# A change to a kernel

A Trainium2 kernel in Tile. Each change is traced through the code before it is run; then its result is given, and at the end why.

## The inputs

From the reference program:

~~~python
D_MODEL = 1024
BATCH = 1
SEQ = 512
DEPTH = 2
CHUNK = 64
NORM_EPS = 1e-6
FFN_HALF = 0.5
D_FF = 2816
A_HEAD_DIM = 64
A_WIDTH = D_MODEL // 2
A_HEADS = A_WIDTH // A_HEAD_DIM
W_LORA = 64
A_LORA = 64
G_LORA = 128
GN_EPS = 64e-5
A_PROJ = 3 * A_WIDTH + W_LORA + A_LORA + G_LORA
A_SPLITS = (A_WIDTH, 2 * A_WIDTH, 3 * A_WIDTH, 3 * A_WIDTH + W_LORA,
            3 * A_WIDTH + W_LORA + A_LORA)
B_WIDTH = D_MODEL // 2
B_BLOCKS = 8
B_BLOCK_DIM = B_WIDTH // B_BLOCKS
CONV_WIDTH = 4
LRU_C = 8.0
IN_PROJ = A_PROJ + 2 * B_WIDTH
C_HEAD_DIM = 64
C_HEADS = D_MODEL // C_HEAD_DIM
C_WIDTH = C_HEADS * C_HEAD_DIM
Q_BLOCK = 128
HEAD_DIM = 64
N_HEADS_A = 12
N_KV_A = 4
IDX_HEADS = 8
IDX_DIM = 64
IDX_ROPE_DIM = 32
TOPK_MAX = 256
DIL_PATTERNS = ((128, 1), (512, 4), (2048, 16))
HEADS_PER_DIL = 4
N_MEM_HEADS = 4
MEM_TOKENS = 256
D_FF_2 = ((8 * D_MODEL // 3 + 255) // 256) * 256
BLK = 128
ROPE_THETA = 10000.0
EPS = 1e-6
NEG = -1e30
A_IN = sum(A_SIZES)
B_IN = sum(B_SIZES)
def setup_inputs(seed=0):
    out = dict(first_inputs(seed))
    for name, value in second_inputs(seed + 1).items():
        if name != "x":
            out[name + "_2"] = value
    return out
def setup_inputs(seed=0):
    import zlib
    import numpy as np
    out = dict(_drawn_inputs(seed))
    spreads = {}
    factors = {'l0_k_k': 4.692,
     'l0_k_a': 3.303,
     'l0_lnx_b': 3.348,
     'l0_gate_a_b': 8.0,
     'l0_gate_x_b': 8.0,
     'l1_ffn1_post_g': 2.854,
     'l1_ffn2_post_g': 3.45,
     'l0_norm_mix_2': 6.44,
     'l0_norm_mem_2': 8.0,
     'l0_norm_ffn_2': 6.388,
     'l1_norm_mix_2': 8.0,
     'l1_norm_mem_2': 8.0,
     'l1_norm_ffn_2': 6.972}
    for name, (base, spread) in spreads.items():
        noise = np.random.default_rng([zlib.crc32(name.encode()), seed]).standard_normal(out[name].shape)
        drawn = base * np.exp(spread * noise) if base else spread * noise
        out[name] = __import__('jax').numpy.asarray(drawn.astype(out[name].dtype))
    for name, factor in factors.items():
        out[name] = (out[name] * factor).astype(out[name].dtype)
    return out
~~~

## The kernel

This version passes the check below. Parts that the changes do not touch are left out, as marked.

~~~python
import math
from contextlib import ExitStack, contextmanager
import numpy as np
import concourse.bass as bass
import concourse.bacc as bacc
import concourse.tile as tile
from concourse import mybir
from concourse.bass_utils import run_bass_kernel_spmd
F32 = mybir.dt.float32
F32R = mybir.dt.float32r
I32 = mybir.dt.int32
AF = mybir.ActivationFunctionType
ALU = mybir.AluOpType
AX = mybir.AxisListType.X
PSUM = bass.MemoryType.PSUM
T = 512
D = 1024
FF = 2816
NF = FF // 128
NH = NF // 2
BIG = -(2.0 ** 100)
SENT = -3.0e38
A_PAIRS = ((0, 3), (1, 4), (2, 5), (6, 9), (7, 10), (8, 11))
GAINS = (
# ... lines 25 to 30 left out
MIXVEC = ("l0_mu", "l0_w0", "l0_a0", "l0_k_k", "l0_k_a", "l0_r_k", "l0_lnx_g",
          "l0_lnx_b", "l0_conv_b", "l0_gate_a_b", "l0_gate_x_b", "l0_lambda")
def _tiles(w):
    k, m = w.shape
    return np.ascontiguousarray(w.reshape(k // 128, 128, m // 128, 128).transpose(2, 1, 0, 3))
def _cols(v):
    return v.reshape(-1, 128).T
# ... lines 38 to 40 left out
    parts, off = [], {}
    def put(name, a):
        off[name] = (sum(x.shape[1] for x in parts), a.shape[1])
        parts.append(np.ascontiguousarray(a, np.float32))
# ... lines 45 to 65 left out
        low = (t // s % 2 == 1) & (jj // s == t // s - 1)
        up = (jj // s % 2 == 1) & (t // s == jj // s - 1)
# ... lines 68 to 72 left out
CST, COFF, MIXC, PRED = _consts()
# ... lines 74 to 103 left out
    for k, n in (("a", "l0"), ("b", "l1")):
        o[k + "_w_mem"] = _tiles(g[n + "_w_mem_kv_2"])
        o[k + "_in"] = _tiles(g[n + "_w_gate_up_2"])
        o[k + "_out"] = _tiles(g[n + "_w_down_2"])
    o["cst"], o["mixc"], o["pred"] = CST, MIXC, PRED
    return o
class Net:
    AHEAD = 4
    SPLIT = 2
    SLOTS = {"X": 8, "xs": 16, "o": 8, "k": 5, "p": 13, "c0": 13, "c1": 13}
    BANKS = {"m": 2, "a0": 3, "a1": 3}
    def __init__(s, ctx, tc, a):
        s.tc, s.nc, s.a = tc, tc.nc, a
        pool = lambda name, bufs=1, **k: ctx.enter_context(tc.tile_pool(name=name, bufs=bufs, **k))
        s.kp, s.wp, s.cp = pool("const"), pool("weights"), pool("chunks")
        s.sp, s.ps = pool("small"), pool("psum", space=PSUM)
        s.items, s.raw, s.split_ = [], {}, {}
        nc = s.nc
        s.tag, s.at = "p", "a0"
        s.X = [s.c(tag="X") for _ in range(8)]
        for c in range(8):
            nc.sync.dma_start(s.X[c], a["xT"][c * 128:(c + 1) * 128, :])
        s.scratch = pool("scratch", space=bass.MemoryType.DRAM).tile([D, T], F32, name="scratch")
        nv = a["vec"].shape[1]
        s.vec = s.kp.tile([128, nv], F32, name="vec")
        nc.sync.dma_start(s.vec, a["vec"])
        cst = s.kp.tile([128, CST.shape[1]], F32, name="cst")
        nc.sync.dma_start(cst, a["cst"])
        s.k = {n: cst[:, o:o + w] for n, (o, w) in COFF.items()}
        s.voff, o = {}, 0
        for n in GAINS:
            s.voff[n] = o
            o += 8
        for n in MIXVEC:
            s.voff[n] = o
            o += 14 if n == "l0_mu" else 4
        s.voff["conv"] = o
        s.half = s.kp.tile([128, 8 * len(GAINS)], F32, name="half")
        nc.vector.tensor_scalar_mul(s.half, s.vec[:, :8 * len(GAINS)], 0.5)
        s.eps = s.kp.tile([128, 1], F32, name="eps")
        nc.vector.memset(s.eps, 1e-6)
        s.identr = s.kp.tile([128, 128], F32R, name="identr")
        nc.scalar.activation(s.identr, s.k["ident"], AF.Copy)
        s.strictr = s.kp.tile([128, 128], F32R, name="strictr")
        nc.scalar.activation(s.strictr, s.k["strict"], AF.Copy)
        s.flip = 0
    def c(s, dt=F32, wide=False, tag=None):
        tag = tag or s.tag
        t = s.cp.tile([128, 516], dt, tag=tag, name=tag, bufs=s.SLOTS[tag])
        return t if wide else t[:, :512]
    def small(s, cols, dt=F32):
        return s.sp.tile([128, 64], dt, tag="s" + s.tag, name="s" + s.tag, bufs=8)[:, :cols]
    def bank(s, tag=None):
        tag = tag or s.at
        return s.ps.tile([128, 512], F32, tag=tag, name=tag, bufs=s.BANKS[tag])
    @contextmanager
    def stream(s, i):
        old = s.tag, s.at
        s.tag, s.at = f"c{i % 2}", f"a{i % 2}"
        yield
        s.tag, s.at = old
    def v(s, name, j=0, half=False):
        o = s.voff[name] + j
        return (s.half if half else s.vec)[:, o:o + 1]
    def wjob(s, ap, fn):
        s.items.append((ap, fn))
    def job(s, fn):
        s.items.append((None, fn))
    def run(s):
        w = [it for it in s.items if it[0] is not None]
        dma = spl = k = 0
        for ap, fn in s.items:
# ... lines 176 to 178 left out
            while dma < len(w) and dma <= k + s.AHEAD:
                shape = list(w[dma][0].shape)
                t = s.wp.tile([128, 8, 128], F32, tag="raw", name="raw", bufs=3)[:, :shape[1], :shape[2]]
# ... lines 182 to 184 left out
            while spl < len(w) and spl <= k + s.SPLIT:
                t = s.raw.pop(spl)
                shape = list(t.shape)
                h, l = (s.wp.tile([128, 8, 128], F32R, tag=n, name=n, bufs=3)[:, :shape[1], :shape[2]]
# ... lines 189 to 194 left out
            k += 1
    def mm3(s, out, w, xs, start=True, stop=True):
        h, l = w
        n = len(xs)
        for c, (xh, xl) in enumerate(xs):
            s.nc.tensor.matmul(out, l[:, c, :], xh, start=start and c == 0, stop=False)
            s.nc.tensor.matmul(out, h[:, c, :], xl, start=False, stop=False)
            s.nc.tensor.matmul(out, h[:, c, :], xh, start=False, stop=stop and c == n - 1)
    def dot3(s, out, qs, ks, start=True, stop=True):
        (qh, ql), (kh, kl) = qs, ks
        s.nc.tensor.matmul(out, ql, kh, start=start, stop=False)
        s.nc.tensor.matmul(out, qh, kl, start=False, stop=False)
        s.nc.tensor.matmul(out, qh, kh, start=False, stop=stop)
    def lin(s, w, xs=None, n=T, bank="m"):
        o = s.bank(bank)
        m = w[0].shape[2]
        s.mm3(o[:m, :n], w, xs or s.xs)
        return o
    def hl(s, src, gain=None, cols=T, tags=(None, None)):
        h, l = (s.c(F32R, tag=t)[:, :cols] for t in tags)
        if gain is None:
            s.nc.scalar.activation(h, src, AF.Copy)
            s.nc.vector.tensor_sub(l, src, h)
        else:
            s.nc.scalar.activation(h, src, AF.Copy, scale=gain)
            s.nc.vector.scalar_tensor_tensor(l, src, gain, h, op0=ALU.mult, op1=ALU.subtract)
        return h, l
    def tables(s, name):
        return s.tc.keep_in_program_order(s.nc.scalar.preload_act_table_set(name)).ins
    def copy(s, out, src):
        s.flip ^= 1
        if s.flip:
            s.nc.scalar.activation(out, src, AF.Copy)
        else:
            s.nc.vector.tensor_copy(out, src)
    def sumsq(s, src, first, acc=None):
        if first:
            acc = s.c()
            s.nc.scalar.activation(acc, src, AF.Square)
            return acc
        q = s.c()
        s.nc.scalar.activation(q, src, AF.Square)
        s.nc.gpsimd.tensor_add(acc, acc, q)
        return acc
    def rstd(s, acc, n=T):
        b = s.bank()[:, :n]
        s.nc.tensor.matmul(b, s.k["mean"], acc, start=True, stop=True)
        q, r = s.c()[:, :n], s.c()[:, :n]
        s.nc.scalar.activation(q, b, AF.Sqrt, bias=s.eps)
        s.nc.vector.reciprocal(r, q)
        return r
    def enter(s, c, gain):
        if c == 0:
            s.xs_next = []
        if gain is not None:
            s.xs_next.append(s.hl(s.X[c], s.v(gain, c), tags=("xs", "xs")))
            if gain in s.SPILL:
                s.nc.sync.dma_start(s.scratch[128 * c:128 * c + 128, :], s.X[c])
        s.acc = s.sumsq(s.X[c], c == 0, getattr(s, "acc", None))
        if c == 7:
            s.xs, s.R = s.xs_next, None
    def norm(s):
        if s.R is None:
            s.R = s.rstd(s.acc)
        return s.R
    def begin(s, gain):
        def f():
            for c in range(8):
                s.enter(c, gain)
        s.job(f)
    SPILL = ("l0_mix_pre_g", "l0_norm_mix_2", "l1_norm_mix_2")
    def reload(s):
        s.X = [s.c(tag="X") for _ in range(8)]
        for c in range(8):
            s.nc.sync.dma_start(s.X[c], s.scratch[128 * c:128 * c + 128, :])
    def mixed(s, w, outs, nxt, post=None):
        xs = []
        def f():
            if nxt_spilled:
                s.reload()
            xs.extend(s.hl(o, tags=("xs", "xs")) for o in outs)
        nxt_spilled = s.gain in s.SPILL
        s.job(f)
        s.project([[(s.a[w], lambda: xs)]], nxt, post)(0)
    def project(s, parts, nxt, post=None, half=False):
        st = {}
        def out(pi, si, m):
            def f(*w):
                n = len(parts[pi])
                if si == 0:
                    st["o"] = s.bank(("m", "a0", "a1")[m % 3])
                o = st["o"]
                s.mm3(o, w, parts[pi][si][1](), si == 0, si == n - 1)
                if si < n - 1:
                    return
                last = pi == len(parts) - 1
                if post is None:
                    s.nc.vector.tensor_add(s.X[m], s.X[m], o)
                    if last:
                        s.enter(m, nxt)
                    return
                y = st.setdefault("y", {})
                if pi == 0:
                    y[m] = s.c(tag="o")
                    s.nc.scalar.activation(y[m], o, AF.Copy)
                else:
                    s.nc.vector.tensor_add(y[m], y[m], o)
                if last:
                    st["acc"] = s.sumsq(y[m], m == 0, st.get("acc"))
            return f
        def fin():
            r = s.rstd(st["acc"])
            for m in range(8):
                y = st["y"][m]
                s.nc.vector.scalar_tensor_tensor(y, y, s.v(post, m, half), r, op0=ALU.mult, op1=ALU.mult)
                (s.nc.gpsimd if m % 2 else s.nc.vector).tensor_add(s.X[m], s.X[m], y)
                s.enter(m, nxt)
        def emit(pi):
            for m in range(8):
                for si, (w, _) in enumerate(parts[pi]):
                    s.wjob(w[m], out(pi, si, m))
            if post is not None and pi == len(parts) - 1:
                s.job(fin)
        return emit
    def ffn(s, w_in, w_out, nxt, post=None):
        w_in, w_out = s.a[w_in], s.a[w_out]
        act, st = [], {}
        def gate(*w):
            st["g"] = s.lin(w)
            s.norm()
        def up(*w):
            o, nc = s.lin(w, bank=f"a{len(act) % 2}"), s.nc
            t1, t2, t3 = s.c(), s.c(), s.c()
            nc.vector.tensor_mul(t1, st["g"], s.R)
            nc.scalar.activation(t2, t1, AF.Silu)
            nc.vector.tensor_mul(t3, o, s.R)
            nc.vector.tensor_mul(t3, t3, t2)
            act.append(s.hl(t3, tags=("c0", "c1")))
        emit = s.project([[(w_out[:, :, a:b, :], lambda a=a, b=b: act[a:b]) for a, b in half]
                          for half in (((0, 6), (6, 11)), ((11, 17), (17, 22)))], nxt, post, True)
        for h in range(2):
            for j in range(h * NH, (h + 1) * NH):
                s.wjob(w_in[j], gate)
                s.wjob(w_in[NF + j], up)
            emit(h)
    def to_rows(s, src, n=4, tag=None):
        b, o = s.bank(), s.c(tag=tag)
        for i in range(n):
            s.nc.tensor.transpose(b[:, i * 128:(i + 1) * 128], src[:, i * 128:(i + 1) * 128], s.k["ident"])
        s.copy(o[:, :n * 128], b[:, :n * 128])
        return o.rearrange("p (n f) -> p n f", f=128)
    def turn(s, blocks):
        b, o = s.bank(), s.c()
        for i, x in enumerate(blocks):
            s.nc.tensor.transpose(b[:, i * 128:(i + 1) * 128], x, s.k["ident"])
        n = len(blocks) * 128
        s.copy(o[:, :n], b[:, :n])
        return o
    CAUSAL = [[(0, 0), (0, 2)], [(1, 0), (1, 2)], [(0, 3)], [(1, 3)], [(0, 1)], [(1, 1)]]
    def causal_scores(s, q, k, unit, strict=False):
        att = {}
# ... lines 356 to 366 left out
        return att
    def causal_values(s, att, v):
        lay = [[(0, 0, b) for b in range(4)], [(1, 0, b) for b in range(4)],
               [(0, 1, b) for b in (1, 2, 3)] + [(0, 3, 3)],
               [(1, 1, b) for b in (1, 2, 3)] + [(1, 3, 3)],
               [(0, 2, 2), (0, 2, 3), (1, 2, 2), (1, 2, 3)]]
        at = {}
# ... lines 374 to 379 left out
        for kb in range(4):
# ... lines 381 to 383 left out
        return o
    def stick(s, nxt):
        nc = s.nc
        w = s.a["l1_w_qkv"]
        outs, st = [], {}
        def unit(z, spans, n, att):
            e, sp, cu = s.c()[:, :n], s.c()[:, :n], s.c()[:, :n]
            nc.scalar.activation(e, z[:, :n], AF.Abs)
# ... lines 392 to 404 left out
        def q(*w):
            if s.R is None:
                s.R8 = s.c()
                nc.vector.tensor_scalar_mul(s.R8, s.norm(), 0.125)
                st["pre"] = s.tables("natural_log_exp_and_others")
            o, t = s.lin(w), s.c()
            nc.vector.tensor_mul(t, o, s.R8)
            st["q"] = s.hl(t)
        def k(*w):
            o, t = s.lin(w), s.c()
            nc.vector.tensor_mul(t, o, s.R)
            st["k"] = s.hl(t)
        def v(*w):
            o, t = s.lin(w), s.c()
            nc.vector.tensor_mul(t, o, s.R)
            with s.stream(len(outs)):
                vt = s.to_rows(t)
                att = s.causal_scores(st["q"], st["k"], unit, True)
                b = s.causal_values(att, vt)
            outs.append(s.c(tag="o"))
            nc.scalar.activation(outs[-1], b, AF.Copy)
# ... lines 426 to 430 left out
    def even(s, nxt):
        nc, a = s.nc, s.a
        w, outs, st = a["l0_w_in"], [None] * 8, {}
        CE = math.exp(-0.5)
        def setup():
# ... lines 436 to 449 left out
            st["eps"], st["spc"] = (s.sp.tile([128, 64], F32, tag="st", name="st", bufs=2)[:, :n] for n in (1, 4))
# ... lines 451 to 467 left out
        def shifted(o, j, tag=None):
            t, d = s.c(wide=True), s.c(tag=tag)
            nc.gpsimd.memset(t[:, 0:1], 0.0)
            nc.vector.tensor_mul(t[:, 1:513], o, s.norm())
            nc.gpsimd.tensor_sub(d, t[:, 0:512], t[:, 1:513])
            nc.vector.scalar_tensor_tensor(d, d, s.v("l0_mu", j), t[:, 1:513], op0=ALU.mult, op1=ALU.add)
            return d
        def lora(*wt):
            st["la"] = shifted(s.lin(wt), 12, "k")
            nc.scalar.activation(st["la"][0:64], st["la"][0:64], AF.Tanh)
        def glora(*wt):
            st["sg"] = shifted(s.lin(wt), 13, "k")
            nc.scalar.activation(st["sg"], st["sg"], AF.Sigmoid)
        def keep(name, j):
            def f(*wt):
                st[name] = shifted(s.lin(wt), j)
            return f
        def full(lhsT, rhs):
            b = s.bank()
            nc.tensor.matmul(b, lhsT, rhs, start=True, stop=True)
            return b
        def wkv(p):
            r, k, v = st["r"], st["k"], st["v"]
            sl = slice(128 * p, 128 * p + 128)
            low, up, upi, eye = st["mask"]
            sg, av = s.c(), s.c()
            nc.scalar.activation(sg, full(st["wa"][0:64, sl], st["la"][0:64]), AF.Sigmoid, bias=s.v("l0_w0", p))
            nc.scalar.activation(av, full(st["wa"][64:128, sl], st["la"][64:128]), AF.Sigmoid, bias=s.v("l0_a0", p))
            kk, q = s.c(), s.c()
            nc.vector.tensor_scalar_mul(kk, k, s.v("l0_k_k", p))
            nc.scalar.activation(q, kk, AF.Square)
            nc.scalar.activation(q, full(s.k["bones"], q), AF.Sqrt)
            nc.vector.tensor_scalar_max(q, q, 1e-12)
            nc.vector.reciprocal(q, q)
            nc.gpsimd.tensor_mul(kk, kk, q)
            cl, pin, pinv, pex = s.c(), s.c(), s.c(), s.c()
            nc.vector.tensor_tensor_scan(cl, st["reset"], sg, 0.0, ALU.mult, ALU.add)
            nc.scalar.activation(pin, cl, AF.Exp, scale=-CE)
            nc.scalar.activation(pinv, cl, AF.Exp, scale=CE)
            nc.gpsimd.tensor_sub(pex, cl, sg)
            nc.scalar.activation(pex, pex, AF.Exp, scale=-CE)
            pcs = s.small(8)
            nc.vector.tensor_copy(pcs, pin[:, 63::64])
            al, be, ka, rho, kp = s.c(), s.c(), s.c(), s.c(), s.c()
            nc.vector.tensor_mul(al, kk, pex)
            nc.gpsimd.tensor_mul(be, kk, av)
            nc.vector.scalar_tensor_tensor(be, be, -1.0, pinv, op0=ALU.mult, op1=ALU.mult)
            nc.vector.tensor_scalar(kp, av, -1.0, s.v("l0_k_a", p), op0=ALU.add, op1=ALU.mult)
            nc.vector.scalar_tensor_tensor(kp, kp, 1.0, k, op0=ALU.add, op1=ALU.mult)
            nc.gpsimd.tensor_mul(ka, kp, pinv)
            nc.gpsimd.tensor_mul(rho, r, pin)
            bon = s.c()
            nc.vector.scalar_tensor_tensor(bon, r, s.v("l0_r_k", p), kp, op0=ALU.mult, op1=ALU.mult)
            b = full(s.k["bones"], bon)
            nc.vector.tensor_mul(bon, v, b)
            alr, ber, kar, vr = (s.to_rows(x) for x in (al, be, ka, v))
            blk = lambda x, h, c: x[64 * h:64 * h + 64, 64 * c:64 * c + 64]
            u = lambda x, e, h, cp: x[64 * e:64 * e + 64, 256 * h + 64 * cp:256 * h + 64 * cp + 64]
            row = lambda x, e, h, cp: x[64 * e:64 * e + 64, cp, 64 * h:64 * h + 64]
            four = [(h, e, cp) for cp in range(4) for h, e in ((0, 0), (1, 1), (0, 1), (1, 0))]
            def inner(x, y, mask):
                bs, o = [s.bank(), s.bank()], s.c()
                for h, e, cp in four:
                    nc.tensor.matmul(bs[h][64 * e:64 * e + 64, 64 * cp:64 * cp + 64], blk(x, h, 2 * cp + e),
                                     blk(y, h, 2 * cp + e), start=True, stop=True)
                for h in range(2):
                    nc.vector.tensor_mul(o[:, 256 * h:256 * h + 256].rearrange("p (c t) -> p c t", t=64),
                                         bs[h][:, :256].rearrange("p (c t) -> p c t", t=64),
                                         mask.unsqueeze(1).to_broadcast([128, 4, 64]))
                return o
            nm, lak = inner(al, be, low), inner(al, ka, low)
            nt, mrb, mrk = inner(be, al, up), inner(be, rho, upi), inner(ka, rho, upi)
            def inside(lhsT, rhs):
                b = s.bank()
                for h, e, cp in four:
                    nc.tensor.matmul(u(b, e, h, cp), lhsT(e, h, cp), rhs(e, h, cp), start=True, stop=True)
                return b
            at = lambda x: lambda e, h, cp: u(x, e, h, cp)
            eight = lambda x: x.rearrange("p (u t) -> p u t", t=64)
            wide = lambda x: x.unsqueeze(1).to_broadcast([128, 8, 64])
            inv, tr = s.c(), s.c()
            nc.gpsimd.tensor_copy(eight(inv), wide(eye))
            nc.gpsimd.tensor_copy(eight(tr), wide(eye))
            nc.vector.copy_predicated(eight(inv), wide(st["pred"][0][0]), eight(nm))
            nc.vector.copy_predicated(eight(tr), wide(st["pred"][0][1]), eight(nt))
            for l in range(1, 6):
                m1 = s.c()
                s.copy(m1, inside(at(nt), at(inv)))
                bd = inside(at(tr), at(m1)) if l < 5 else None
                be_ = inside(at(m1), at(tr))
                if l < 5:
                    nc.vector.copy_predicated(eight(inv), wide(st["pred"][l][0]), eight(bd))
                nc.vector.copy_predicated(eight(tr), wide(st["pred"][l][1]), eight(be_))
            gt, uu, alt = s.c(), s.c(), s.c()
            s.copy(gt, inside(at(lak), at(tr)))
            s.copy(uu, inside(at(gt), lambda e, h, cp: row(vr, e, h, cp)))
            bs = [s.bank(), s.bank()]
            for h, e, cp in four:
                nc.tensor.matmul(bs[e][64 * h:64 * h + 64, 64 * cp:64 * cp + 64], row(alr, e, h, cp),
                                 u(tr, e, h, cp), start=True, stop=True)
            for e in range(2):
                s.copy(alt.rearrange("p (c e t) -> p e c t", e=2, t=64)[:, e],
                       bs[e][:, :256].rearrange("p (c t) -> p c t", t=64))
            S = [s.sp.tile([128, 128], F32, tag="S", name="S", bufs=4) for _ in range(2)]
            for x in S:
                nc.gpsimd.memset(x, 0.0)
            sa, y, yc = s.c(), s.bank(), s.bank()
            for c in range(8):
                cp, e = c // 2, c % 2
                es, cs, old, new = slice(64 * e, 64 * e + 64), slice(64 * c, 64 * c + 64), S[c % 2], S[1 - c % 2]
                if c:
                    b = s.bank()
                    nc.tensor.matmul(b[es, :128], alt[:, cs], old, start=True, stop=True)
                    pick = lambda x: x[es].rearrange("p (h c t) -> p h c t", h=2, t=64)[:, :, cp, :]
                    nc.vector.tensor_add(pick(sa), b[es, :128].rearrange("p (h t) -> p h t", t=64), pick(uu))
                sx = sa if c else uu
                if c < 7:
                    b = s.bank()
                    for h in range(2):
                        hs = slice(64 * h, 64 * h + 64)
                        nc.tensor.matmul(b[hs, :64], row(kar, e, h, cp), row(vr, e, h, cp), start=True, stop=False)
                        nc.tensor.matmul(b[hs, :64], row(ber, e, h, cp), u(sx, e, h, cp), start=False, stop=True)
                    for h in range(2):
                        hs, pc = slice(64 * h, 64 * h + 64), pcs[64 * h:64 * h + 64, c:c + 1]
                        if c:
                            keep_ = s.small(64)
                            nc.gpsimd.tensor_scalar_mul(keep_[hs], old[hs, hs], pc)
                            nc.vector.scalar_tensor_tensor(new[hs, hs], b[hs, :64], pc, keep_[hs],
                                                           op0=ALU.mult, op1=ALU.add)
# ... lines 597 to 620 left out
            def f(*wt):
                o, t, xc = s.lin(wt), s.c(wide=True), s.c()
                cw = lambda i: s.v("conv", 4 * i + c)
                nc.gpsimd.memset(t[:, 0:3], 0.0)
                nc.vector.tensor_mul(t[:, 3:515], o, s.norm())
                nc.vector.tensor_scalar(xc, t[:, 0:512], cw(0), s.v("l0_conv_b", c), op0=ALU.mult, op1=ALU.add)
                for i in range(1, 4):
                    nc.vector.scalar_tensor_tensor(xc, t[:, i:i + 512], cw(i), xc, op0=ALU.mult, op1=ALU.add)
                r, ig, av, th, h = (s.c() for _ in range(5))
                cs, spc = slice(128 * c, 128 * c + 128), st["spc"][:, c:c + 1]
                nc.scalar.activation(r, full(st["ga"][:, cs], xc), AF.Sigmoid, bias=s.v("l0_gate_a_b", c))
                nc.scalar.activation(ig, full(st["gx"][:, cs], xc), AF.Sigmoid, bias=s.v("l0_gate_x_b", c))
                nc.scalar.activation(th, r, AF.Tanh, scale=spc)
                nc.scalar.activation(av, r, AF.Exp, scale=spc)
                nc.scalar.activation(r, av, AF.Square)
                nc.vector.scalar_tensor_tensor(th, r, 1.0, th, op0=ALU.add, op1=ALU.mult)
                nc.scalar.activation(th, th, AF.Sqrt, scale=-1.0)
                nc.gpsimd.tensor_mul(ig, ig, xc)
                nc.gpsimd.tensor_mul(ig, ig, th)
                nc.vector.tensor_tensor_scan(h, av, ig, 0.0, ALU.mult, ALU.add)
                st["h", c] = h
            return f
        def gb(c):
            def f(*wt):
                o, t = s.lin(wt), s.c()
                nc.vector.tensor_mul(t, o, s.R)
                nc.scalar.activation(t, t, AF.Gelu_apprx_tanh)
                h = st["h", c]
                outs[4 + c] = s.c(tag="o")
                nc.gpsimd.tensor_mul(outs[4 + c], h, t)
            return f
        def chain(p):
            with s.stream(p):
                wkv(p)
# ... lines 655 to 675 left out
        c1 = 6.28125
# ... lines 677 to 686 left out
        nc.scalar.activation(cos, r, AF.Sin, scale=-1.0, bias=half_pi)
        return cos, sin
    def rope(s, o, tabs, swaps, view=lambda x: x, cview=lambda x: x, rows=128):
        nc = s.nc
        t, sw, out = s.c(), s.c(), s.c()
        nc.vector.tensor_mul(t[:rows], o[:rows], s.norm()[:rows])
        for a, b, n in swaps:
            for base in range(0, rows, 64):
                nc.sync.dma_start(sw[base + b:base + b + n], t[base + a:base + a + n])
        nc.gpsimd.tensor_mul(t[:rows], t[:rows], tabs[0][:rows])
        nc.vector.tensor_mul(sw[:rows], sw[:rows], tabs[1][:rows])
        nc.vector.tensor_add(cview(out[:rows]), view(t[:rows]), view(sw[:rows]))
        return out
    FULL = ((32, 0, 32), (0, 32, 32))
    PART = ((16, 0, 16), (0, 16, 16), (32, 32, 32))
    def soften(s, z, spans, bias, att, stat=None):
        nc = s.nc
        for i, (h, b, o, w) in enumerate(spans):
            p, m = s.c()[:, :w], s.small(4)
            mx, dn = stat(h, b) if stat else (m[:, 0:1], m[:, 1:2])
            if bias is None:
                nc.vector.tensor_reduce(mx, z[:, o:o + w], axis=AX, op=ALU.max)
                src = z[:, o:o + w]
            else:
                nc.vector.tensor_tensor_reduce(p, z[:, o:o + w], bias(h, b), 1.0, SENT, ALU.add, ALU.max, mx)
                src = p
            nc.vector.tensor_scalar_mul(m[:, 2:3], mx, -0.125)
            nc.scalar.activation(p, src, AF.Exp, scale=0.125, bias=m[:, 2:3], accum_out=dn)
            nc.vector.reciprocal(m[:, 3:4], dn)
            nc.gpsimd.tensor_scalar_mul(p, p, m[:, 3:4])
            att[h, b] = p
    def memory(s, w, gain, wq, outs, at):
        nc, a = s.nc, s.a
        st = {}
        def load():
            mt = [s.c() for _ in range(4)]
            acc = s.c()
            for i in range(4):
                nc.sync.dma_start(mt[i].rearrange("p (c t) -> p c t", c=2),
                                  a["memT"][256 * i:256 * i + 256, :].rearrange("(c p) t -> p c t", p=128))
                if i == 0:
                    nc.scalar.activation(acc, mt[0], AF.Square)
                else:
                    q = s.c()
                    nc.scalar.activation(q, mt[i], AF.Square)
                    nc.gpsimd.tensor_add(acc, acc, q)
            nc.gpsimd.tensor_add(acc[:, :256], acc[:, :256], acc[:, 256:])
            st["x"] = []
            for i in range(4):
                h, l = s.c(F32R), s.c(F32R)
                for j in range(2):
                    cs, g = slice(256 * j, 256 * j + 256), s.v(gain, 2 * i + j)
                    nc.scalar.activation(h[:, cs], mt[i][:, cs], AF.Copy, scale=g)
                    nc.vector.scalar_tensor_tensor(l[:, cs], mt[i][:, cs], g, h[:, cs],
                                                   op0=ALU.mult, op1=ALU.subtract)
                    st["x"].append((h[:, cs], l[:, cs]))
            st["r"] = s.rstd(acc[:, :256], 256)
        def kv(j):
            def f(*wt):
                o, t = s.lin(wt, st["x"], 256), s.c()
                nc.vector.tensor_mul(t[:, :256], o[:, :256], st["r"])
                st[j] = s.hl(t[:, :256], cols=256) if j < 2 else s.to_rows(t, 2)
            return f
        def attend(ch):
            def f(*wt):
                o, t = s.lin(wt), s.c()
                nc.vector.tensor_mul(t, o, s.norm())
                q, k, v, att = s.hl(t), st[ch], st[2 + ch], {}
                outs[at + ch] = s.c(tag="o")
                with s.stream(ch):
                    core(q, k, v, att, outs[at + ch])
            return f
        def core(q, k, v, att, out):
                for h in range(2):
                    r = slice(64 * h, 64 * h + 64)
                    for b in (0, 2):
                        z = s.bank()
                        for i in range(2):
                            s.dot3(z[:, 256 * i:256 * i + 256],
                                   [x[r, 128 * (b + i):128 * (b + i) + 128] for x in q], [x[r] for x in k])
                        s.soften(z, [(h, b + i, 256 * i, 256) for i in range(2)], None, att)
                pv = s.bank()
                for kb in range(2):
                    ts = [s.turn([att[h, b][:, 128 * kb:128 * kb + 128] for b in range(4)]) for h in range(2)]
                    for h in range(2):
                        nc.tensor.matmul(pv[64 * h:64 * h + 64], v[:, kb, 64 * h:64 * h + 64], ts[h],
                                         start=kb == 0, stop=kb == 1)
                nc.scalar.activation(out, pv, AF.Copy)
        s.job(load)
        for j in range(4):
            s.wjob(w[j], kv(j))
        for ch in range(2):
            s.wjob(wq[ch], attend(ch))
    def topk(s, nxt):
        nc, a = s.nc, s.a
        w, outs, st = a["a_w_in"], [None] * 8, {"qi": []}
        def tables():
            s.tabs = s.rope_tables(0, "k")
            st["tabi"] = s.rope_tables(1, "X")
        def qi(*wt):
            st["qi"].append(s.hl(s.rope(s.lin(wt), st["tabi"], s.PART), tags=("c0", "c0")))
        def kw(*wt):
            o = s.lin(wt)
            k = s.rope(o, st["tabi"], s.PART, rows=64)
            nc.sync.dma_start(k[64:128], k[0:64])
            st["ki"] = s.hl(k, tags=("c0", "c0"))
            t = s.c()
            nc.vector.tensor_mul(t[64:72], o[64:72], s.R[64:72])
            b, wi = s.bank(), s.sp.tile([128, 64], F32, tag="st", name="st", bufs=2)[:, :32]
            for i in range(4):
                nc.tensor.matmul(b[:, 8 * i:8 * i + 8], t[64:72, 128 * i:128 * i + 128],
                                 s.k["ident"][64:72, 64:72], start=True, stop=True)
            nc.vector.tensor_scalar_mul(wi, b[:, :32], 8 ** -0.5 * 64 ** -0.5)
            st["bias"] = [s.k["window"][:, 128:256]]
# ... lines 801 to 822 left out
        def key(j):
            def f(*wt):
                st["k", j] = s.hl(s.rope(s.lin(wt), s.tabs, s.FULL), tags=("X", "X"))
            return f
        def val(j):
            def f(*wt):
                o, t = s.lin(wt), s.c()
                nc.vector.tensor_mul(t, o, s.R)
                st["v", j] = s.to_rows(t, tag="X")
            return f
        def heads(i):
            def f(*wt):
                q = s.hl(s.rope(s.lin(wt), s.tabs, s.FULL))
                outs[i] = s.c(tag="o")
                with s.stream(i):
                    att = s.causal_scores(q, st["k", i // 3], lambda z, sp, n, at: s.soften(
                        z, sp, lambda h, b: st["bias"][b], at))
                    nc.scalar.activation(outs[i], s.causal_values(att, st["v", i // 3]), AF.Copy)
            return f
        s.job(tables)
        for j in range(4):
            s.wjob(w[j], qi)
        s.wjob(a["a_w_kw"], kw)
        for j in range(2):
            s.wjob(w[10 + j], key(j))
            s.wjob(w[12 + j], val(j))
        s.memory(a["a_w_mem"], "l0_norm_mem_2", w[14:16], outs, 6)
        for i in range(6):
            s.wjob(w[4 + i], heads(i))
        s.mixed("a_w_out", outs, nxt)
    def dilated(s, nxt):
        nc, a = s.nc, s.a
        w, outs, st, O = a["b_w_in"], [None] * 4, {}, {}
        def tables():
            if not hasattr(s, "tabs"):
                s.tabs = s.rope_tables(0, "k")
            st["mx"], st["dn"] = (s.sp.tile([128, 64], F32, tag="st", name="st", bufs=2)[:, :48] for _ in range(2))
        def views(g):
            d = 4 ** g
            if d == 1:
                return (lambda x: x), (lambda x: x)
            return (lambda x: x.rearrange("p (i r) -> p r i", r=d)), (lambda x: x.rearrange("p (r i) -> p r i", r=d))
        def rot(g, name):
            nat, cls = views(g)
            def f(*wt):
                st[name] = s.hl(s.rope(s.lin(wt), s.tabs, s.FULL, nat, cls))
            return f
        def attend(g, ch):
            nat, cls = views(g)
            win = s.k["window"]
            bias = (lambda h, b: win[:, :256] if b else win[:, 128:]) if g == 0 else \
                (lambda h, b: win[:, 128:]) if g == 1 else (lambda h, b: s.k["classes"])
            def stat(h, b):
                i = 16 * g + 4 * (2 * ch + h) + b
                return st["mx"][:, i:i + 1], st["dn"][:, i:i + 1]
            def f(*wt):
                o, t = s.lin(wt), s.c()
                nc.vector.tensor_mul(cls(t), nat(o), nat(s.R))
                with s.stream(g * 2 + ch):
                    core_(g, ch, nat, cls, bias, stat, s.to_rows(t))
            return f
        def core_(g, ch, nat, cls, bias, stat, v):
                q, k, att = st["q"], st["k"], {}
                for h in range(2):
# ... lines 887 to 916 left out
        def combine():
# ... lines 918 to 925 left out
                    nc.tensor.transpose(b[:4, 128 * i:128 * i + 128], lv[:, g, i, :], s.k["ident"])
# ... lines 927 to 931 left out
            for x in L:
                nc.vector.tensor_sub(x, x, m)
                nc.scalar.activation(x, x, AF.Exp)
            nc.vector.tensor_add(m, L[0], L[1])
            nc.vector.tensor_add(m, m, L[2])
            nc.vector.reciprocal(m, m)
            for x in L:
                nc.vector.tensor_mul(x, x, m)
            for ch in range(2):
                for g in range(3):
                    b = s.bank()
                    nc.tensor.matmul(b, s.k["sel"][:4, 128 * ch:128 * ch + 128], L[g], start=True, stop=True)
                    nc.vector.tensor_mul(O[g, ch], O[g, ch], b)
                    if g:
                        nc.gpsimd.tensor_add(O[0, ch], O[0, ch], O[g, ch])
                outs[ch] = O[0, ch]
        s.job(tables)
        for g in range(3):
            for ch in range(2):
                s.wjob(w[6 * g + ch], rot(g, "q"))
                s.wjob(w[6 * g + 2 + ch], rot(g, "k"))
                s.wjob(w[6 * g + 4 + ch], attend(g, ch))
        s.job(combine)
        s.memory(a["b_w_mem"], "l1_norm_mem_2", w[18:20], outs, 2)
        s.mixed("b_w_out", outs, nxt)
def build(tc, a, out, stages=None):
    with ExitStack() as ctx:
        s = Net(ctx, tc, a)
        plan = [
            ("f0", "l0_ffn1_pre_g", lambda n: s.ffn("l0_ffn1_in", "l0_ffn1_out", n, "l0_ffn1_post_g")),
            ("m0", "l0_mix_pre_g", lambda n: s.even(n)),
            ("f1", "l0_ffn2_pre_g", lambda n: s.ffn("l0_ffn2_in", "l0_ffn2_out", n, "l0_ffn2_post_g")),
            ("f2", "l1_ffn1_pre_g", lambda n: s.ffn("l1_ffn1_in", "l1_ffn1_out", n, "l1_ffn1_post_g")),
            ("m1", "l1_mix_pre_g", lambda n: s.stick(n)),
            ("f3", "l1_ffn2_pre_g", lambda n: s.ffn("l1_ffn2_in", "l1_ffn2_out", n, "l1_ffn2_post_g")),
            ("d0", "l0_norm_mix_2", lambda n: s.topk(n)),
            ("e0", "l0_norm_ffn_2", lambda n: s.ffn("a_in", "a_out", n)),
            ("d1", "l1_norm_mix_2", lambda n: s.dilated(n)),
            ("e1", "l1_norm_ffn_2", lambda n: s.ffn("b_in", "b_out", n)),
        ]
        if stages is not None:
            plan = [p for p in plan if p[0] in stages]
        s.begin(plan[0][1])
        for i, (_, gain, f) in enumerate(plan):
            s.gain = gain
            f(plan[i + 1][1] if i + 1 < len(plan) else None)
        def final():
            r = s.norm() if stages is None or "final" in stages else None
            for c in range(8):
                o = s.c()
                if r is None:
                    s.nc.vector.tensor_copy(o, s.X[c])
                else:
                    s.nc.vector.scalar_tensor_tensor(o, s.X[c], s.v("final_norm_2", c), r,
                                                     op0=ALU.mult, op1=ALU.mult)
                s.nc.sync.dma_start(out[c * 128:(c + 1) * 128, :], o)
        s.job(final)
        s.run()
def kernel(**inputs):
    arrays = arrange(inputs)
    nc = bacc.Bacc("TRN2", target_bir_lowering=False, num_devices=1)
    aps = {n: nc.dram_tensor(f"in_{n}", a.shape, mybir.dt.from_np(a.dtype), kind="ExternalInput").ap()
           for n, a in arrays.items()}
    out = nc.dram_tensor("out_0_dram", (D, T), F32, kind="ExternalOutput").ap()
    with tile.TileContext(nc) as tc:
        build(tc, aps, out)
    r = run_bass_kernel_spmd(nc, [{f"in_{n}": a for n, a in arrays.items()}], core_ids=[0])
    return np.ascontiguousarray(r.results[0]["out_0_dram"].T)[None]
~~~

## The check

Each version is built for the chip and then run in the instruction-level simulator with its race detector on. The run must end, and the outputs must be finite and agree with the reference within bounds. A version can fail by a data race, a semaphore race, a deadlock, NaN or inf, wrong values, a read of memory that it has not written, or a refusal by the build. The simulator fills memory that was never written with NaN and refuses most reads of bytes that still belong to an earlier tile. Tile gives a tile its slot at its first write; tiles of one tag take their slots in the order in which the code first writes them, while other ready work may be reordered; a deadlock over slots is found when the kernel is built. The race detector takes semaphore waits and drains, with what follows from them, as order. Queue order serves between TensorE's matmuls and transposes, except in the row-tile case below; on another engine it does not order a compute instruction's write after an earlier compute instruction's read, whatever the distance. It also counts as data races, when nothing orders them, two engines on one PSUM bank and 32-partition quadrant, reads included; two matmuls from different row tiles of one tiling mode into one bank and quadrant; and two Pool instructions in which different Q7 cores both read or both write the same 16 partitions, the cores being counted from each operand's start partition. A wait on an engine's compute instruction covers its earlier compute instructions. Most reads of SBUF or PSUM bytes last written under another tensor's name are refused, padding included.

## Change 1, to the kernel above

~~~diff
--- before.py
+++ after.py
@@ -110,7 +110,7 @@
 class Net:
     AHEAD = 4
     SPLIT = 2
-    SLOTS = {"X": 8, "xs": 16, "o": 8, "k": 5, "p": 13, "c0": 13, "c1": 13}
+    SLOTS = {"X": 8, "xs": 16, "o": 8, "k": 8, "p": 12, "c0": 12, "c1": 12}
     BANKS = {"m": 2, "a0": 3, "a1": 3}
     def __init__(s, ctx, tc, a):
         s.tc, s.nc, s.a = tc, tc.nc, a
@@ -119,7 +119,7 @@
         s.sp, s.ps = pool("small"), pool("psum", space=PSUM)
         s.items, s.raw, s.split_ = [], {}, {}
         nc = s.nc
-        s.tag, s.at = "p", "a0"
+        s.tag, s.at = "p", "m"
         s.X = [s.c(tag="X") for _ in range(8)]
         for c in range(8):
             nc.sync.dma_start(s.X[c], a["xT"][c * 128:(c + 1) * 128, :])
@@ -259,9 +259,14 @@
         return s.R
     def begin(s, gain):
         def f():
+            if gain in s.MEMORY:
+                s.memory_load(s.MEMORY[gain][1])
             for c in range(8):
                 s.enter(c, gain)
         s.job(f)
+        if gain in s.MEMORY:
+            s.memory_keys(s.MEMORY[gain][0])
+    MEMORY = {"l0_norm_mix_2": ("a_w_mem", "l0_norm_mem_2"), "l1_norm_mix_2": ("b_w_mem", "l1_norm_mem_2")}
     SPILL = ("l0_mix_pre_g", "l0_norm_mix_2", "l1_norm_mix_2")
     def reload(s):
         s.X = [s.c(tag="X") for _ in range(8)]
@@ -310,11 +315,17 @@
                 (s.nc.gpsimd if m % 2 else s.nc.vector).tensor_add(s.X[m], s.X[m], y)
                 s.enter(m, nxt)
         def emit(pi):
+            if pi == len(parts) - 1 and nxt in s.MEMORY:
+                s.job(lambda: s.memory_load(s.MEMORY[nxt][1]))
             for m in range(8):
                 for si, (w, _) in enumerate(parts[pi]):
                     s.wjob(w[m], out(pi, si, m))
-            if post is not None and pi == len(parts) - 1:
+            if pi < len(parts) - 1:
+                return
+            if post is not None:
                 s.job(fin)
+            if nxt in s.MEMORY:
+                s.memory_keys(s.MEMORY[nxt][0])
         return emit
     def ffn(s, w_in, w_out, nxt, post=None):
         w_in, w_out = s.a[w_in], s.a[w_out]
@@ -715,66 +726,77 @@
             nc.vector.reciprocal(m[:, 3:4], dn)
             nc.gpsimd.tensor_scalar_mul(p, p, m[:, 3:4])
             att[h, b] = p
-    def memory(s, w, gain, wq, outs, at):
+    def memory_load(s, gain):
         nc, a = s.nc, s.a
-        st = {}
-        def load():
-            mt = [s.c() for _ in range(4)]
-            acc = s.c()
-            for i in range(4):
-                nc.sync.dma_start(mt[i].rearrange("p (c t) -> p c t", c=2),
-                                  a["memT"][256 * i:256 * i + 256, :].rearrange("(c p) t -> p c t", p=128))
-                if i == 0:
-                    nc.scalar.activation(acc, mt[0], AF.Square)
-                else:
-                    q = s.c()
-                    nc.scalar.activation(q, mt[i], AF.Square)
-                    nc.gpsimd.tensor_add(acc, acc, q)
-            nc.gpsimd.tensor_add(acc[:, :256], acc[:, :256], acc[:, 256:])
-            st["x"] = []
-            for i in range(4):
-                h, l = s.c(F32R), s.c(F32R)
-                for j in range(2):
-                    cs, g = slice(256 * j, 256 * j + 256), s.v(gain, 2 * i + j)
-                    nc.scalar.activation(h[:, cs], mt[i][:, cs], AF.Copy, scale=g)
-                    nc.vector.scalar_tensor_tensor(l[:, cs], mt[i][:, cs], g, h[:, cs],
-                                                   op0=ALU.mult, op1=ALU.subtract)
-                    st["x"].append((h[:, cs], l[:, cs]))
-            st["r"] = s.rstd(acc[:, :256], 256)
+        s.mem = st = {"x": []}
+        acc = s.c()
+        for i in range(4):
+            t = s.c()
+            nc.sync.dma_start(t.rearrange("p (c t) -> p c t", c=2),
+                              a["memT"][256 * i:256 * i + 256, :].rearrange("(c p) t -> p c t", p=128))
+            q = acc if i == 0 else s.c()
+            nc.scalar.activation(q, t, AF.Square)
+            if i:
+                nc.gpsimd.tensor_add(acc, acc, q)
+            h, l = s.c(F32R, tag="xs"), s.c(F32R, tag="xs")
+            for j in range(2):
+                cs, g = slice(256 * j, 256 * j + 256), s.v(gain, 2 * i + j)
+                nc.scalar.activation(h[:, cs], t[:, cs], AF.Copy, scale=g)
+                nc.vector.scalar_tensor_tensor(l[:, cs], t[:, cs], g, h[:, cs], op0=ALU.mult, op1=ALU.subtract)
+                st["x"].append((h[:, cs], l[:, cs]))
+        nc.gpsimd.tensor_add(acc[:, :256], acc[:, :256], acc[:, 256:])
+        st["acc"] = acc
+    def memory_keys(s, w):
+        nc, st = s.nc, {}
         def kv(j):
             def f(*wt):
+                if j == 0:
+                    st.update(s.mem)
+                    s.mem = st
+                    st["r"] = s.rstd(st["acc"][:, :256], 256)
+                    st["vs"] = s.c(tag="k")
                 o, t = s.lin(wt, st["x"], 256), s.c()
                 nc.vector.tensor_mul(t[:, :256], o[:, :256], st["r"])
-                st[j] = s.hl(t[:, :256], cols=256) if j < 2 else s.to_rows(t, 2)
+                if j < 2:
+                    hl = s.c(F32R, tag="k")
+                    st[j] = hl[:, :256], hl[:, 256:]
+                    nc.scalar.activation(hl[:, :256], t[:, :256], AF.Copy)
+                    nc.vector.tensor_sub(hl[:, 256:], t[:, :256], hl[:, :256])
+                else:
+                    st[j] = st["vs"][:, 256 * (j - 2):256 * (j - 1)].rearrange("p (n f) -> p n f", f=128)
+                    b = s.bank()
+                    for i in range(2):
+                        nc.tensor.transpose(b[:, i * 128:(i + 1) * 128], t[:, i * 128:(i + 1) * 128], s.k["ident"])
+                    s.copy(st["vs"][:, 256 * (j - 2):256 * (j - 1)], b[:, :256])
             return f
+        for j in range(4):
+            s.wjob(s.a[w][j], kv(j))
+    def memory(s, wq, outs, at):
+        nc = s.nc
         def attend(ch):
             def f(*wt):
+                st = s.mem
                 o, t = s.lin(wt), s.c()
                 nc.vector.tensor_mul(t, o, s.norm())
                 q, k, v, att = s.hl(t), st[ch], st[2 + ch], {}
                 outs[at + ch] = s.c(tag="o")
                 with s.stream(ch):
-                    core(q, k, v, att, outs[at + ch])
+                    for h in range(2):
+                        r = slice(64 * h, 64 * h + 64)
+                        for b in (0, 2):
+                            z = s.bank()
+                            for i in range(2):
+                                s.dot3(z[:, 256 * i:256 * i + 256],
+                                       [x[r, 128 * (b + i):128 * (b + i) + 128] for x in q], [x[r] for x in k])
+                            s.soften(z, [(h, b + i, 256 * i, 256) for i in range(2)], None, att)
+                    pv = s.bank()
+                    for kb in range(2):
+                        ts = [s.turn([att[h, b][:, 128 * kb:128 * kb + 128] for b in range(4)]) for h in range(2)]
+                        for h in range(2):
+                            nc.tensor.matmul(pv[64 * h:64 * h + 64], v[:, kb, 64 * h:64 * h + 64], ts[h],
+                                             start=kb == 0, stop=kb == 1)
+                    nc.scalar.activation(outs[at + ch], pv, AF.Copy)
             return f
-        def core(q, k, v, att, out):
-                for h in range(2):
-                    r = slice(64 * h, 64 * h + 64)
-                    for b in (0, 2):
-                        z = s.bank()
-                        for i in range(2):
-                            s.dot3(z[:, 256 * i:256 * i + 256],
-                                   [x[r, 128 * (b + i):128 * (b + i) + 128] for x in q], [x[r] for x in k])
-                        s.soften(z, [(h, b + i, 256 * i, 256) for i in range(2)], None, att)
-                pv = s.bank()
-                for kb in range(2):
-                    ts = [s.turn([att[h, b][:, 128 * kb:128 * kb + 128] for b in range(4)]) for h in range(2)]
-                    for h in range(2):
-                        nc.tensor.matmul(pv[64 * h:64 * h + 64], v[:, kb, 64 * h:64 * h + 64], ts[h],
-                                         start=kb == 0, stop=kb == 1)
-                nc.scalar.activation(out, pv, AF.Copy)
-        s.job(load)
-        for j in range(4):
-            s.wjob(w[j], kv(j))
         for ch in range(2):
             s.wjob(wq[ch], attend(ch))
     def topk(s, nxt):
@@ -846,7 +868,7 @@
         for j in range(2):
             s.wjob(w[10 + j], key(j))
             s.wjob(w[12 + j], val(j))
-        s.memory(a["a_w_mem"], "l0_norm_mem_2", w[14:16], outs, 6)
+        s.memory(w[14:16], outs, 6)
         for i in range(6):
             s.wjob(w[4 + i], heads(i))
         s.mixed("a_w_out", outs, nxt)
@@ -952,7 +974,7 @@
                 s.wjob(w[6 * g + 2 + ch], rot(g, "k"))
                 s.wjob(w[6 * g + 4 + ch], attend(g, ch))
         s.job(combine)
-        s.memory(a["b_w_mem"], "l1_norm_mem_2", w[18:20], outs, 2)
+        s.memory(w[18:20], outs, 2)
         s.mixed("b_w_out", outs, nxt)
 def build(tc, a, out, stages=None):
     with ExitStack() as ctx:
~~~

### Trace

1. The hunks, in order.
- `SLOTS`: k goes 5→8; p, c0 and c1 go 13→12.
- `s.at`: the default PSUM tag goes from "a0" (3 banks) to "m" (2 banks).
- `begin`/`MEMORY`: memory hooks. The first gain is `l0_ffn1_pre_g`, so they are not taken.
- `emit`: `memory_load` before the last part and `memory_keys` after it, when `nxt` is in `MEMORY` (stages f3 and e0).
- `memory_load`: p tiles `t`, `q`, `acc`; eight h/l tiles now under tag xs.
- `memory_keys`: `rstd` moves to kv(0); keys and values go into three k tiles; banks m.
- `memory`: `core` is inlined and reads `s.mem`.
- The two callers drop two arguments.

2. SBUF. The chunk slots were 8+16+8+5+39 = 76 and are now 8+16+8+8+36 = 76, each [128, 516] of 4 bytes. No growth.

3. Tag xs, 16 slots. Can 8 memory tiles and the 16 tiles of `enter` coexist?
- `memory_load` runs in `emit(1)`, after the last gate/up matmul has read the old 16 tiles, so it gets its 8 slots.
- `enter` fills the other 8 for m = 0..3. For m = 4..7, `s.hl(..., tags=("xs","xs"))` waits until kv(3)'s `s.lin(wt, st["x"], 256)` has read the memory tiles.
- Does kv need anything behind those blocked writes? Its p tiles follow those of `sumsq`, which reads only `s.X[c]`. Its m banks follow those of `project`, released by `tensor_add(s.X[m], s.X[m], o)` or the add into `y`, and in f3 also the `rstd` bank of `fin`, released by the Sqrt. Its weights follow the out weights.
- None of these reads xs, and ready work may be reordered, so kv drains and m = 4..7 proceed. The same holds in e0, where `enter` sits inside `out`.

4. Tag m, two banks, as default.
- `gate` holds `st["g"]` and takes one more in `s.norm()`. That bank is freed by the Sqrt alone: 2.
- `shifted`, `rope` and `val` each hold `o` plus one more.
- `kw` holds `o` and `b`, with `t` formed from `o` first.
- kv takes rstd, lin0, lin1, lin2, b, lin3, b, each freed by the `tensor_mul` or copy that follows it.
- No printed place needs three. Parts of `setup`, `topk` and `combine` are left out.

5. New names.
- `hl[:, :256]` is written by ScalarE. VectorE then writes `hl[:, 256:]` from `t` and that half; the columns are disjoint.
- `st["vs"]` columns 0:256 are copied at j=2 and 256:512 at j=3. `attend(0)` reads the first and `attend(1)` the second, both later.
- `acc[:, :256]` is folded before `rstd` reads it.
- GpSimd touches only SBUF.
- `s.mem` is replaced by e0's load only after topk's `attend` jobs have been traced.

6. Tags k and p. By the printed lines, tag k holds 2 rope tables and 3 memory tiles, leaving 3 spare unless a left-out line uses them; the 3 memory tiles match the growth of 3. During `fin`, p holds the memory `acc`, `st["acc"]`, `q`, `r`, `s.acc` and one square, which is about 6 of 12.

7. Tags c0 and c1 outside `wkv`.
- `ffn`: 11 h tiles in c0 and 11 l tiles in c1 per half, freed by `emit(0)`. 11 ≤ 12.
- `topk`: `qi` 8 plus `ki` 2 gives 10.
- Memory `attend`: 8 `att` plus 2 `ts` gives 10.

All of these fit in 12.

8. `wkv` under `s.stream(p)`, counting live c tiles, with the slot taken at first write and freed after the last read.
- After `bon` is formed, `al, be, ka, rho, bon` are live: 5.
- `alr, ber, kar, vr`: 9. `nm`: 10. `lak`: 11.
- `inner(be, al, up)`: the matmuls finish with `al` before `nt` is written, so 11.
- `mrb`: `be` leaves, 11. `mrk`: `ka` leaves, 11 including `rho`.
- `inv`: 12. `copy_predicated(eight(inv), ..., eight(nm))` frees `nm`: 11. `tr`: 12.
- `m1 = s.c()` at l=1 is the next write. It is the 13th tile if `rho` is still live and the 12th if not.

9. Which tiles cannot leave before `m1`?
- `nt` and `inv` are read again for l = 2..5.
- `tr` is read by `inside(at(tr), at(m1))`.
- `lak` and `alr` are read against the finished `tr`. `vr`, `kar` and `ber` are read after the l loop. That makes 8, by printed lines.
- `bon`, once rewritten by `tensor_mul(bon, v, b)`, and `mrb` and `mrk` have no printed reader, so theirs lie past line 596. The banks `y` and `yc` are first written after every `inside` bank of the same tag, so a matmul into them cannot run ahead of `m1`. That makes 11, and `m1` makes 12.

10. The count of 12 without `rho` disagrees with the constant 13 of the passing code.
- Lines 597 to 620, which write `y` and `yc`, are left out.
- In the printed loop, `old` is read only by the `alt` matmul and by `keep_`.
- `mrb` and `mrk` carry masked products within a chunk (`upi`), so they cannot bring the direct term in the state of earlier chunks to the output. That term needs receptance scaled by decay against `old`.
- The tile holding that product is `rho`, from `tensor_mul(rho, r, pin)`. Forming it again later would keep `pin`, also a c tile, in its place.
- `old` for c ≥ 1 depends on `uu`, hence on `tr`, hence on `m1`.
- One of the two tiles therefore stays live, and the peak is 13. That matches the old constant, which no other printed user of c0 or c1 approaches (11 at most, step 7).

11. With 12 slots, `s.copy(m1, ...)` waits for a free c0 slot. The holders are `rho, bon, alr, ber, kar, vr, lak, nt, mrb, mrk, inv, tr`. Each has a remaining reader that depends on `m1`, directly or through the bank order. Tag order places `tr` before `m1`, so no reordering lowers the count. This is a cycle over slots, met at p=0 in stage m0, before any of the moved memory code.

12. Weighing.
- The xs overcommit, the two-bank default and the new k tiles close on printed lines.
- The c0/c1 cut meets a peak of 13 in `wkv`, independent of schedule, and such a cycle is found at build.
- The remaining doubt is the late reader of `rho`, which follows from the recurrence and the constant 13 rather than from a printed line. Without it the peak is exactly 12 and the version could pass.
- The expected outcome is a deadlock over c0 slots at the first `m1`.

Verdict before the run: it deadlocks (chance of passing: 20 in 100).

### Result

The version deadlocked.

~~~text
DeadlockException: Deadlock detected!
Tile S_5145 (needed by I-5147, InstMemset from kernel.py::584) is waiting for a slot of tag 'S' (without tag= or offset=, a tile's tag is its name) of pool 'small' (bufs=4); all of that tag's slots are held by S_3393, S_3394, S_4269, S_4270.
Tile X_6285 (needed by I-6293, InstDMACopy from kernel.py::274) is waiting for a slot of tag 'X' (without tag= or offset=, a tile's tag is its name) of pool 'chunks' (bufs=8); all of that tag's slots are held by X_2652, X_2653, X_2654, X_2655, X_2660, X_2662, X_2664, X_2666.
Tile c0_3077 (needed by I-3095, InstActivation from kernel.py::227) is waiting for a slot of tag 'c0' (without tag= or offset=, a tile's tag is its name) of pool 'chunks' (bufs=12); all of that tag's slots are held by c0_2924, c0_2933, c0_2939, c0_2946, c0_2953, c0_2960, c0_2989, c0_3010, c0_3031, c0_3052, c0_3071, c0_3072.
Tile c1_3953 (needed by I-3971, InstTensorCopy from kernel.py::229) is waiting for a slot of tag 'c1' (without tag= or offset=, a tile's tag is its name) of pool 'chunks' (bufs=12); all of that tag's slots are held by c1_3800, c1_3809, c1_3815, c1_3822, c1_3829, c1_3836, c1_3865, c1_3886, c1_3907, c1_3928, c1_3947, c1_3948.
Tile p_5478 (needed by I-5481, InstTensorTensor from kernel.py::483) is waiting for a slot of tag 'p' (without tag= or offset=, a tile's tag is its name) of pool 'chunks' (bufs=12); all of that tag's slots are held by p_2736, p_3606, p_3652, p_4482, p_4528, p_4565, p_4602, p_4639, p_5358, p_5404, p_5441, p_5477.
Tile wh_6335 (needed by I-6337, InstActivation from kernel.py::190) is waiting for a slot of tag 'wh' (without tag= or offset=, a tile's tag is its name) of pool 'weights' (bufs=3); all of that tag's slots are held by wh_5485, wh_6193, wh_6251.
[cut]
~~~

## Trying a fix

Steps 8 to 11 found it. `c0_3077` is the first `m1`; the twelve holders, `c0_2924` (`rho`) and `c0_2933` (`bon`) through `c0_3072` (`tr`), match that list. `"c0": 12, "c1": 12` set it off. Per chain, one long-lived tile needs other room, and tag k gained three slots.

~~~diff
--- before.py
+++ after.py
@@ -528,5 +528,5 @@
             nc.gpsimd.tensor_mul(ka, kp, pinv)
             nc.gpsimd.tensor_mul(rho, r, pin)
-            bon = s.c()
+            bon = s.c(tag="k")
             nc.vector.scalar_tensor_tensor(bon, r, s.v("l0_r_k", p), kp, op0=ALU.mult, op1=ALU.mult)
             b = full(s.k["bones"], bon)
~~~

With `bon` under tag k, `m1` is the twelfth tile of c0 or c1, and the later `gt`, `uu`, `alt` and `sa` stay below that. In `even`, five k slots sufficed before, so eight leave three for `bon`, and the two concurrent chains need two. SBUF stays at 76 chunk slots. The remaining risks are a fault that this one hid, such as a left-out line that holds three banks of tag m, or a shortage in tag p. Passing is likelier than not. Chance of passing: 77 in 100.

The patched version passed the check.

The run confirms that twelve slots suffice in c0 and c1 once `bon` lies under tag k, and shows no second fault; the patched version was not run on a chip. The patch cures the fault and adds no needless order. It gives up none of the change, only slack in tag k. That five k slots sufficed for `even` follows from the passing kernel; the late readers of `bon` and `rho` are left out.

## Why change 1 failed

A tile waits while all slots of its tag are held, and a slot whose tile still has a use behind the waiting write cannot come free. The rule comes from the message and from the check's text on slots. Before the change, the thirteenth slot of c0 and c1 protected the `l` loop of `wkv`: it took `m1` while the twelve tiles before it stayed live.

On a chip. The build stops while the instructions are being ordered, so no program exists and nothing reaches a chip.

The trace in hindsight. Steps 8 to 11 decided it, and they hold. Steps 9 and 10 rested on left-out lines for the late readers of `bon`, `mrb`, `mrk` and `rho`. The message bears out the count, since the tiles were still held at `m1`.

Step 6's three spare k slots was a guess about unprinted users, and step 4 could not see parts of `setup`, `topk` and `combine`. Step 4 also slips on one detail: the `rstd` bank in kv(0) is freed by the `Sqrt` activation, not by a `tensor_mul` or copy; the count of banks is unchanged.

The patched version keeps the xs sharing, the two-bank default, 12 p slots and the new k tiles, so the conclusions of steps 3 to 6, that these do not deadlock, hold for the build and the simulator.

To carry over. When a change lowers a tag's slot count, count that tag's live tiles (first write to last read) at each new tile in its heaviest user. A count above the slots is a deadlock only if no held tile of the tag can reach its last use without the waiting write; otherwise the write merely waits, as in tag xs (step 3). Treat the old constant as a likely exact peak until the count shows slack.
